# A change to a kernel

A Trainium2 kernel in Tile. Each change is traced through the code before it is run; then its result is given, and at the end why.

## The inputs

From the reference program:

~~~python
D_MODEL = 1024
BATCH = 1
SEQ = 512
DEPTH = 2
GRID_W = 64
CTX_LEN = 256
D_CONV = 512
CONV_K = 31
D_SSD = 512
SSD_HEADDIM = 64
SSD_HEADS = D_SSD // SSD_HEADDIM
SSD_GROUPS = 2
SSD_STATE = 128
SSD_CONV_K = 5
SSD_CHUNK = 128
D_BC = SSD_GROUPS * SSD_STATE
D_XBC = D_SSD + 2 * D_BC
D_MIX = D_CONV + D_SSD
D_IN = 2 * D_CONV + D_SSD + D_XBC + 2 * SSD_HEADS
MOE_GROUPS = 4
MOE_PER_GROUP = 4
N_EXPERTS = MOE_GROUPS * MOE_PER_GROUP
MOE_TOPK = 2
EXPERT_FF = 256
RMS_EPS = 1e-6
LN_EPS = 1e-5
kernel_name = "hymba_conformer_ssd_hmoe_prefix_dit"
_drawn_inputs = setup_inputs
def setup_inputs(seed: int = 0) -> dict:
    key = jax.random.key(seed)
    ks = iter(jax.random.split(key, 40))
    f32 = jnp.float32
    def nrm(shape, scale):
        return scale * jax.random.normal(next(ks), shape, f32)
    def gain(shape):
        return 1.0 + nrm(shape, 0.02)
    dt0 = jnp.exp(jax.random.uniform(next(ks), (DEPTH, 2, SSD_HEADS), f32,
                                     math.log(1e-3), math.log(1e-1)))
    return {
        "x": nrm((BATCH, SEQ, D_MODEL), 1.0),
        "c": nrm((BATCH, D_MODEL), 1.0),
        "ctx": nrm((BATCH, CTX_LEN, D_MODEL), 1.0),
        "c_ctx": nrm((D_MODEL,), 1.0),
        "w_ada": nrm((DEPTH, D_MODEL, 6 * D_MODEL), 0.5 * D_MODEL ** -0.5),
        "b_ada": nrm((DEPTH, 6 * D_MODEL), 0.02),
        "g_mix": gain((DEPTH, D_MODEL)),
        "g_ffn": gain((DEPTH, D_MODEL)),
        "w_in": nrm((DEPTH, D_MODEL, D_IN), D_MODEL ** -0.5),
        "conv_w": nrm((DEPTH, CONV_K, D_CONV), CONV_K ** -0.5),
        "conv_b": nrm((DEPTH, D_CONV), 0.02),
        "conv_ln_g": gain((DEPTH, D_CONV)),
        "conv_ln_b": nrm((DEPTH, D_CONV), 0.02),
        "ssd_conv_w": nrm((DEPTH, SSD_CONV_K, D_XBC), SSD_CONV_K ** -0.5),
        "ssd_conv_b": nrm((DEPTH, D_XBC), 0.02),
        "dt_bias": dt0 + jnp.log(-jnp.expm1(-dt0)),
        "a_log": jnp.log(jax.random.uniform(next(ks), (DEPTH, 2, SSD_HEADS), f32, 1.0, 16.0)),
        "d_skip": gain((DEPTH, SSD_HEADS)),
        "ssd_norm_g": gain((DEPTH, D_SSD)),
        "w_out": nrm((DEPTH, D_MIX, D_MODEL), D_MIX ** -0.5),
        "w_router_group": nrm((DEPTH, D_MODEL, MOE_GROUPS), D_MODEL ** -0.5),
        "b_router_group": nrm((DEPTH, MOE_GROUPS), 0.01),
        "w_router_expert": nrm((DEPTH, D_MODEL, N_EXPERTS), D_MODEL ** -0.5),
        "b_router_expert": nrm((DEPTH, N_EXPERTS), 0.01),
        "w_gate": nrm((DEPTH, N_EXPERTS, D_MODEL, EXPERT_FF), D_MODEL ** -0.5),
        "w_up": nrm((DEPTH, N_EXPERTS, D_MODEL, EXPERT_FF), D_MODEL ** -0.5),
        "w_down": nrm((DEPTH, N_EXPERTS, EXPERT_FF, D_MODEL), EXPERT_FF ** -0.5),
        "g_final": gain((D_MODEL,)),
    }
def setup_inputs(seed=0):
    import zlib
    import numpy as np
    out = dict(_drawn_inputs(seed))
    spreads = {}
    factors = {'ctx': 3.786,
     'c_ctx': 3.158,
     'g_mix': 3.989,
     'g_ffn': 3.431,
     'conv_b': 4.487,
     'conv_ln_g': 7.657,
     'conv_ln_b': 6.524,
     'ssd_conv_b': 4.738,
     'd_skip': 64.0,
     'ssd_norm_g': 6.37,
     'b_router_group': 8.0,
     'b_router_expert': 8.0,
     'g_final': 9.855}
    for name, (base, spread) in spreads.items():
        noise = np.random.default_rng([zlib.crc32(name.encode()), seed]).standard_normal(out[name].shape)
        drawn = base * np.exp(spread * noise) if base else spread * noise
        out[name] = jnp.asarray(drawn.astype(out[name].dtype))
    for name, factor in factors.items():
        out[name] = (out[name] * factor).astype(out[name].dtype)
    return out
~~~

## The kernel

This version passes the check below. Parts that the changes do not touch are left out, as marked.

~~~python
from contextlib import ExitStack
import concourse.bass as bass
import concourse.tile as tile
from concourse import mybir
from concourse.bass import ds
from concourse._compat import with_exitstack
F32 = mybir.dt.float32
F32R = mybir.dt.float32r
BF = mybir.dt.bfloat16
I32 = mybir.dt.int32
AF = mybir.ActivationFunctionType
OP = mybir.AluOpType
AX = mybir.AxisListType
PSUM = bass.MemoryType.PSUM
DRAM = bass.MemoryType.DRAM
P = 128
D = 1024
NL, NX = 512, 256
NT = NL + NX
K8 = 8
NE = 16
NH = 8
RMS_EPS = 1e-6
LN_EPS = 1e-5
EXTRA = (5, 1)
MAXOV = (11, 7)
def bcast(src, offset, ap):
    return bass.AP(tensor=src.tensor, offset=src.offset + offset, ap=ap)
@with_exitstack
def hybrid_kernel(ctx: ExitStack, tc: tile.TileContext, x, c, ctxt, c_ctx, w_ada, b_ada, g_mix, g_ffn,
                  w_in, conv_w, conv_b, conv_ln_g, conv_ln_b, ssd_conv_w, ssd_conv_b, dt_bias, a_log,
                  d_skip, ssd_norm_g, w_out, w_rg, b_rg, w_re, b_re, w_gate, w_up, w_down, g_final,
                  out, dbg=None, stop=None):
    nc = tc.nc
    dbg = dbg or (lambda *a: None)
    V, G, S, T = nc.vector, nc.gpsimd, nc.scalar, nc.tensor
    const = ctx.enter_context(tc.tile_pool(name="const", bufs=1))
    main = ctx.enter_context(tc.tile_pool(name="main", bufs=1))
    sml = ctx.enter_context(tc.tile_pool(name="sml", bufs=2))
    psum = ctx.enter_context(tc.tile_pool(name="psum", bufs=2, space=PSUM))
    dram = ctx.enter_context(tc.tile_pool(name="dram", bufs=1, space=DRAM))
    def mm_tile():
        return psum.tile([P, 1024], F32, name="mm")
    def tp_tile():
        return psum.tile([P, 512], F32, name="tp")
    def sm_tile():
        return psum.tile([P, 512], F32, name="sm")
    def load_x():
        t = main.tile([P, 6, D], F32, name="bigA")
        nc.sync.dma_start(out=t[:, 0:4, :], in_=x[0].rearrange("(c p) d -> p c d", p=P))
        nc.sync.dma_start(out=t[:, 4:6, :], in_=ctxt[0].rearrange("(c p) d -> p c d", p=P))
        return t
    start_stack = ExitStack()
    startp = start_stack.enter_context(tc.tile_pool(name="startp", bufs=1))
    crow = startp.tile([16, P], F32, name="crow")
    nc.sync.dma_start(out=crow[0:8, :], in_=c[0].rearrange("(k p) -> k p", p=P))
    nc.sync.dma_start(out=crow[8:16, :], in_=c_ctx.rearrange("(k p) -> k p", p=P))
    X = load_x()
    prow = startp.tile([120, P], F32, name="prow")
    for off, n, src in ((0, 8, conv_b), (8, 8, conv_ln_g), (16, 8, conv_ln_b), (24, 16, ssd_conv_b)):
        G.dma_start(out=prow[off:off + n, :], in_=src.rearrange("l (k p) -> (l k) p", p=P))
    G.dma_start(out=prow[40:120, :], in_=ssd_conv_w.rearrange("l t (k p) -> (l t k) p", p=P))
    cwrow = startp.tile([124, 2, P], F32, name="cwrow")
    G.dma_start(out=cwrow, in_=conv_w.rearrange("l t (k p) -> (t k) l p", p=P))
    dtb = const.tile([P, 2, 16], F32, name="dtb")
    G.dma_start(out=dtb.rearrange("p l e -> p (l e)"), in_=bcast(dt_bias, 0, [[0, P], [1, 32]]))
    alog = const.tile([P, 2, 16], F32, name="alog")
    G.dma_start(out=alog.rearrange("p l e -> p (l e)"), in_=bcast(a_log, 0, [[0, P], [1, 32]]))
    dsk = const.tile([P, 2, 8], F32, name="dsk")
    G.dma_start(out=dsk.rearrange("p l e -> p (l e)"), in_=bcast(d_skip, 0, [[0, P], [1, 16]]))
    rb = const.tile([P, 2, 20], F32, name="rb")
    G.dma_start(out=rb[:, :, 0:4], in_=bcast(b_rg, 0, [[0, P], [4, 2], [1, 4]]))
    G.dma_start(out=rb[:, :, 4:20], in_=bcast(b_re, 0, [[0, P], [16, 2], [1, 16]]))
    wr = const.tile([P, 2, K8, 32], F32, name="wr")
    V.memset(wr, 0.0)
    G.dma_start(out=wr[:, :, :, 0:4].rearrange("p l k e -> p (l k) e"),
                in_=w_rg.rearrange("l (k p) e -> p (l k) e", p=P))
    G.dma_start(out=wr[:, :, :, 4:20].rearrange("p l k e -> p (l k) e"),
                in_=w_re.rearrange("l (k p) e -> p (l k) e", p=P))
    ones = const.tile([P, P], F32, name="ones")
    V.memset(ones, 1.0)
    inv512 = const.tile([P, P], F32, name="inv512")
    V.memset(inv512, 1.0 / 512.0)
    def tri(name, pat, cm, op, dt=F32):
        t = const.tile([P, P], dt, name=name)
        G.affine_select(out=t, in_=ones, pattern=[[pat, P]], compare_op=op, fill=0.0, base=0,
                        channel_multiplier=cm)
        return t
    ident = tri("ident", 1, -1, OP.is_equal)
    LE = tri("LE", 1, -1, OP.is_ge)
    GE = tri("GE", -1, 1, OP.is_ge)
    GT = tri("GT", -1, 1, OP.is_gt)
    LT = tri("LT", 1, -1, OP.is_gt)
    LTb = const.tile([P, P], BF, name="LTb")
    V.tensor_copy(LTb, LT)
    onesb = const.tile([P, P], BF, name="onesb")
    V.memset(onesb, 1.0)
    sel8 = const.tile([P, 4, 2], F32, name="sel8")
    G.affine_select(out=sel8, in_=ones[:, 0:8].rearrange("p (j s) -> p j s", s=2),
                    pattern=[[-32, 4], [-1, 2]], compare_op=OP.is_equal, fill=0.0, base=0,
                    channel_multiplier=1)
    selsum = const.tile([P, 20], F32, name="selsum")
    tmp4 = startp.tile([P, 4, 20], F32, name="tmp4")
    G.affine_select(out=tmp4, in_=ones[:, 0:80].rearrange("p (j s) -> p j s", s=20),
                    pattern=[[-32, 4], [-1, 20]], compare_op=OP.is_equal, fill=0.0, base=0,
                    channel_multiplier=1)
    V.tensor_reduce(selsum, tmp4.rearrange("p j s -> p s j"), axis=AX.X, op=OP.add)
    iota128 = const.tile([P, P], F32, name="iota128")
    G.iota(iota128, pattern=[[1, P]], base=0, channel_multiplier=0, allow_small_or_imprecise_dtypes=True)
    tokid = const.tile([P, 6], F32, name="tokid")
    G.iota(tokid, pattern=[[P, 6]], base=0, channel_multiplier=1, allow_small_or_imprecise_dtypes=True)
    base16 = const.tile([P, 16], F32, name="base16")
    G.iota(base16, pattern=[[P, 16]], base=0, channel_multiplier=0, allow_small_or_imprecise_dtypes=True)
    zrow = const.tile([P, 8], F32, name="zrow")
    V.memset(zrow, 0.0)
    mhalf = const.tile([P, 8], F32, name="mhalf")
    V.memset(mhalf, -0.5)
    def columns(rows, n, name, pool=const):
        ps = sm_tile()
        T.transpose(ps[:, :n], rows, ident[:n, :n])
        t = pool.tile([P, n], F32, name=name)
        V.tensor_copy(t, ps[:, :n])
        return t
# ... lines 124 to 126 left out
    csil = startp.tile([P, 16], F32, name="csil")
    S.activation(csil, ccol, AF.Silu)
    cstat = const.tile([P, K8, 16, 2], F32, name="cstat")
    V.tensor_copy(cstat, csil.rearrange("p (s k) -> p k s", s=2)[:, :, None, :].to_broadcast([P, K8, 16, 2]))
    start_stack.close()
    adad = {}
    adaT = {}
    def ada_steps(l, t):
        bt = main.tile([P, 512], F32, name="ad", bufs=3)
        nc.sync.dma_start(out=bt, in_=bcast(b_ada, l * 6144 + t * 2048, [[512, 4], [0, 32], [1, 512]]))
        gm = None
        if t != 1:
            gm = main.tile([P, 512], F32, name="ad", bufs=3)
            lo = 64 if t == 0 else 0
            V.memset(gm[64 - lo:128 - lo, :], 1.0)
            src = g_mix if t == 0 else g_ffn
            nc.sync.dma_start(out=gm[lo:lo + 64, :], in_=bcast(src, l * D, [[512, 2], [0, 32], [1, 512]]))
            V.tensor_scalar(bt[lo:lo + 64, :], bt[lo:lo + 64, :], 1.0, None, op0=OP.add)
        ps = sm_tile()
        for k in range(K8):
            w = main.tile([P, 2048], F32, name="wraw", bufs=3)
            nc.sync.dma_start(out=w, in_=w_ada[l, k * P:(k + 1) * P, t * 2048:(t + 1) * 2048])
            for j in range(4):
                T.matmul(ps[32 * j:32 * j + 32, :], cstat[:, k].rearrange("p r s -> p (r s)"),
                         w[:, j * 512:(j + 1) * 512], start=(k == 0), stop=(k == K8 - 1))
            if k < K8 - 1:
                yield
        sb = bt
        V.tensor_add(sb, ps, bt)
        if gm is not None:
            V.tensor_mul(sb, sb, gm)
        if t == 0:
            ps = sm_tile()
            for cc in range(4):
                T.matmul(ps[:, cc * 8:cc * 8 + 8], sb[:, cc * P:(cc + 1) * P],
                         sel8.rearrange("p j s -> p (j s)"), start=True, stop=True)
            at = const.tile([P, 4, 4, 2], F32, name=f"adaT{l}")
            V.tensor_copy(at.rearrange("p c j s -> p (c j s)"), ps[:, 0:32])
            adaT[l] = at
        else:
            ad = dram.tile([P, 512], F32, name=f"ada{l}{t}")
            nc.scalar.dma_start(out=ad, in_=sb)
            adad[l, t] = ad
        yield
    queue = []
    def ada_fill(n):
        while n and queue:
            if next(queue[0], "end") == "end":
                queue.pop(0)
            else:
                n -= 1
    def shift1(l, k, s):
        return adaT[l][:, k % 4, k // 4, s:s + 1]
    def gain1(l, k, s):
        return adaT[l][:, k % 4, 2 + k // 4, s:s + 1]
    def row_bcast(l, t, jj, s):
        r = main.tile([P, 2, 512], F32, name="t4", bufs=8)
        ad = adad[l, t]
        nc.sync.dma_start(out=r, in_=bcast(ad, (64 * jj + s) * 512, [[0, P], [32 * 512, 2], [1, 512]]))
        return r.rearrange("p h f -> p (h f)")
    def rstd_of(ss, n, width, eps):
        ms = sml.tile([P, 8], F32, name="ms")
        V.tensor_scalar(ms[:, :n], ss[:, :n], 1.0 / width, eps, op0=OP.mult, op1=OP.add)
        r = sml.tile([P, 8], F32, name="rstd")
        G.tensor_tensor(r[:, :n], ms[:, :n], mhalf[:, :n], op=OP.pow)
        return r
    streams = ((0, 4, 0, NL, 0), (4, 6, NL, NT, 1))
    def sumsq(src, ss, i):
        junk = main.tile([P, D], F32, name="t4", bufs=8)
        S.activation(junk, src, AF.Square, accum_out=ss[:, i:i + 1])
    def quarters():
        return [main.tile([P, 4, NT], F32R, name="Hq", bufs=4) for _ in range(4)]
    def modulate(src, n, hi, lo, scale, bias, mode):
        t = main.tile([P, 512], F32, name="t4", bufs=8)
        if mode == 0:
            V.tensor_scalar(t[:, :n], src, scale, bias, op0=OP.mult, op1=OP.add)
        else:
            S.activation(t[:, :n], src, AF.Identity, scale=scale, bias=bias)
        S.copy(hi, t[:, :n])
        (G if mode == 2 else V).tensor_sub(lo, t[:, :n], hi)
    def norm_in(l, X):
        ss = sml.tile([P, 8], F32, name="ss")
        for c0, c1, t0, t1, s in streams:
            for i in range(c0, c1):
                sumsq(X[:, i, :], ss, i)
            r = rstd_of(ss[:, c0:c1], c1 - c0, D, RMS_EPS)
            for i in range(c0, c1):
                V.tensor_scalar(X[:, i, :], X[:, i, :], r[:, i - c0:i - c0 + 1], None, op0=OP.mult)
        raw = None
        if l == 0:
            st = ExitStack()
            raw = st.enter_context(tc.tile_pool(name="rawp", bufs=1)).tile([P, K8, NT], F32, name="raw")
            for c0, c1, t0, t1, s in streams:
                for k in range(K8):
                    ps = tp_tile()
                    for i in range(c0, c1):
                        T.transpose(ps[:, (i - c0) * P:(i - c0 + 1) * P], X[:, i, k * P:(k + 1) * P], ident)
                    (S.copy if k % 2 else V.tensor_copy)(raw[:, k, t0:t1], ps[:, :t1 - t0])
            for _ in ada_steps(0, 0):
                pass
        q = quarters()
        hh, hl = q[0:2], q[2:4]
        for c0, c1, t0, t1, s in streams if l else ((0, 0, 0, NT, 0),):
            for k in range(K8):
                for d0, d1, s in ((t0, t1, s),) if l else ((0, NL, 0), (NL, NT, 1)):
                    n = d1 - d0
                    if raw is None:
                        src = tp_tile()[:, :n]
                        for i in range(c0, c1):
                            T.transpose(src[:, (i - c0) * P:(i - c0 + 1) * P], X[:, i, k * P:(k + 1) * P], ident)
                        mode = k % 2
                    else:
                        src = raw[:, k, d0:d1]
                        mode = 2 if s else 0
                    modulate(src, n, hh[k // 4][:, k % 4, d0:d1], hl[k // 4][:, k % 4, d0:d1],
                             gain1(l, k, s), shift1(l, k, s), mode)
        if raw is not None:
            st.close()
        return (lambda k, a, b: hh[k // 4][:, k % 4, a:b]), (lambda k, a, b: hl[k // 4][:, k % 4, a:b])
    def load_w(src, c0, n, extra=None):
        kper = 8 if n == P else 4
        w = n + (0 if extra is None else 16)
        ts = []
        for k0 in range(0, K8, kper):
            t = main.tile([P, kper, w], F32, name="wp", bufs=2)
            r = src[k0 * P:(k0 + kper) * P]
            nc.sync.dma_start(out=t[:, :, :n], in_=r[:, c0:c0 + n].rearrange("(k p) n -> p k n", p=P))
            if extra is not None:
                nc.sync.dma_start(out=t[:, :, n:w],
                                  in_=r[:, extra:extra + 16].rearrange("(k p) n -> p k n", p=P))
            ts.append(t)
        return ts
    def split_w(raw, eng):
        parts = []
        kper = K8 // len(raw)
        for t in raw:
            hi = main.tile([P, kper, t.shape[2]], F32R, name="t4", bufs=8)
            lo = main.tile([P, kper, t.shape[2]], F32R, name="t4", bufs=8)
            S.copy(hi, t)
            eng.tensor_sub(lo, t, hi)
            parts.append((hi, lo))
        return [(lambda k, a, b, q=q: parts[k // kper][q][:, k % kper, a:b]) for q in range(2)]
    def mm3(dst, k, lh, ll, rh, rl):
        T.matmul(dst, lh, rh, start=(k == 0), stop=False)
        T.matmul(dst, lh, rl, start=False, stop=False)
        T.matmul(dst, ll, rh, start=False, stop=(k == K8 - 1))
    for l in range(2):
        last = l == 1
        hh, hl = norm_in(l, X)
        if l == 0:
            queue.extend(ada_steps(*lt) for lt in ((0, 1), (0, 2), (1, 0), (1, 1), (1, 2)))
        if stop == "norm":
            return
        mix_stack = ExitStack()
        mixp = mix_stack.enter_context(tc.tile_pool(name=f"mix{l}", bufs=1))
        xz = main.tile([P, 2, 6, 512], F32, name="bigA")
        xs, zs = xz[:, 0], xz[:, 1]
        BT = mixp.tile([P, 2, NT], F32, name="BT")
        CT = mixp.tile([P, 2, NT], F32, name="CT")
        vt = [mixp.tile([P, NT], F32, name=f"v{i}") for i in range(4)]
        def proj_T(wh, wl, full):
            ps = mm_tile()
            for k in range(K8):
                for t0, t1 in ((0, NL), (NL, NT))[:2 if full else 1]:
                    mm3(ps[:, t0:t1], k, wh(k, 0, P), wl(k, 0, P),
                        hh(k, t0, t1), hl(k, t0, t1))
            return ps
        ng = NL if last else NT
        wi = w_in[l]
        for i in range(4):
            wh, wl = split_w(load_w(wi, 512 + P * i, P), G)
            ps = proj_T(wh, wl, not last)
            S.activation(vt[i][:, :ng], ps[:, :ng], AF.Sigmoid)
            ada_fill(1)
            wh, wl = split_w(load_w(wi, P * i, P), G)
            ps = proj_T(wh, wl, not last)
            V.tensor_mul(vt[i][:, :ng], ps[:, :ng], vt[i][:, :ng])
            ada_fill(2)
        dtr = mixp.tile([P, 2, 6, 8], F32, name="dtr")
        for half in range(2):
            n = 272 if half == 0 else 256
            wh, wl = split_w(load_w(wi, 1024 + 256 * half, 256, extra=2560 if half == 0 else None), G)
            for i in range(6):
                if last and i >= 4 and half == 1:
                    continue
                only_dt = last and i >= 4
                a = 256 if only_dt else 0
                ps = tp_tile()
                for k in range(K8):
                    mm3(ps[:, a:n], k, hh(k, i * P, (i + 1) * P), hl(k, i * P, (i + 1) * P),
                        wh(k, a, n), wl(k, a, n))
                if not only_dt:
                    S.activation(zs[:, i, half * 256:half * 256 + 256], ps[:, 0:256], AF.Silu)
                if half == 0:
                    V.tensor_add(dtr[:, :, i, :], ps[:, 256:272].rearrange("p (d h) -> p d h", d=2),
                                 dtb[:, l].rearrange("p (d h) -> p d h", d=2))
            ada_fill(3)
        nch = 6
        dts = mixp.tile([P, 2, 6, 8], F32, name="dts")
        dA = mixp.tile([P, 2, 6, 8], F32, name="dA")
        f96 = lambda t: t.rearrange("p d c h -> p (d c h)")
        u = sml.tile([P, 96], F32, name="sp_u")
        den = sml.tile([P, 96], F32, name="sp_d")
        V.tensor_scalar(den, f96(dtr), -1.0, None, op0=OP.mult)
        V.tensor_tensor(den, den, f96(dtr), op=OP.min)
        S.activation(u, den, AF.Exp)
        V.tensor_scalar(den, u, 2.0, None, op0=OP.add)
        V.reciprocal(den, den)
        V.tensor_mul(u, u, den)
        s2 = sml.tile([P, 96], F32, name="sp_s")
        V.tensor_mul(s2, u, u)
        hn = sml.tile([P, 96], F32, name="sp_h")
        V.tensor_scalar(hn, s2, 2.0 / 17.0, 2.0 / 15.0, op0=OP.mult, op1=OP.add)
        for d in (13, 11, 9, 7, 5, 3, 1):
            V.tensor_mul(hn, hn, s2)
            V.tensor_scalar(hn, hn, 2.0 / d, None, op0=OP.add)
        V.tensor_mul(hn, hn, u)
        V.scalar_tensor_tensor(f96(dts), f96(dtr), 0.0, hn, op0=OP.max, op1=OP.add)
        av = sml.tile([P, 16], F32, name="av")
        S.activation(av, alog[:, l], AF.Exp)
        V.tensor_scalar(av, av, -1.0, None, op0=OP.mult)
        V.tensor_mul(dA, dts, av.rearrange("p (d h) -> p d h", d=2)[:, :, None, :].to_broadcast([P, 2, 6, 8]))
        ps = sm_tile()
        dAf, dAb = dA[:, 0].rearrange("p c h -> p (c h)"), dA[:, 1].rearrange("p c h -> p (c h)")
        for a, b, m, r in ((0, 48, LE, dAf), (48, 96, GE, dAb), (96, 144, GT, dAf), (144, 192, LT, dAb),
                           (192, 288, ones, f96(dA))):
            T.matmul(ps[:, a:b], m, r, start=True, stop=True)
        ex = mixp.tile([P, 3, 2, 6, 8], F32, name="ex")
        S.activation(ex.rearrange("p q d c h -> p (q d c h)"), ps[:, :288], AF.Exp)
        V.tensor_mul(ex[:, 1], ex[:, 1], dts)
        def t2_tile():
            return mixp.tile([P, 512], F32, name="t2", bufs=5)
        def hbc(t, d, c, n):
            return t[:, d, c, :, None].to_broadcast([P, NH, n])
        def hview(t):
            return t.rearrange("p (h q) -> p h q", h=NH)
        for ct in range(8):
            wh, wl = split_w(load_w(wi, 1536 + P * ct, P), G)
            full = not (last and ct >= 6)
            ps = proj_T(wh, wl, full)
            xpt = main.tile([P, 776], F32, name="t4", bufs=8)
            for a, b in ((0, 2), (514, 518), (774, 776)):
                G.memset(xpt[:, a:b], 0.0)
            S.copy(xpt[:, 2:514], ps[:, 0:512])
            n = 512
            if full:
                S.copy(xpt[:, 518:774], ps[:, 512:768])
                n = 772
            xa = main.tile([P, 772], F32, name="t4", bufs=8)
            for tap in range(5):
                col = pcol[:, 40 + (l * 5 + tap) * 8 + ct:41 + (l * 5 + tap) * 8 + ct]
                if tap == 0:
                    V.tensor_scalar(xa[:, :n], xpt[:, 0:n], col, None, op0=OP.mult)
                else:
                    V.scalar_tensor_tensor(xa[:, :n], xpt[:, tap:tap + n], col, xa[:, :n],
                                           op0=OP.mult, op1=OP.add)
            bcol = pcol[:, 24 + l * 8 + ct:25 + l * 8 + ct]
            segs = ((0, 512, 0), (512, 768, 516))[:2 if full else 1]
            for t0, t1, a0 in segs:
                if ct < 4:
                    dst = xa[:, a0:a0 + t1 - t0]
                elif ct < 6:
                    dst = BT[:, ct - 4, t0:t1]
                else:
                    dst = CT[:, ct - 6, t0:t1]
                S.activation(dst, xa[:, a0:a0 + t1 - t0], AF.Silu, bias=bcol)
                if ct < 4:
                    pt = tp_tile()
                    nch = (t1 - t0) // P
                    for q in range(nch):
# ... lines 397 to 401 left out
        def tapc(k, ct):
            return cwcol[l][:, k * 4 + ct:k * 4 + ct + 1]
        acc = mixp.tile([P, 4, NT], F32, name="acc")
        def conv_lat(ct, eng):
            src, dst = vt[ct], acc[:, ct]
            eng.tensor_scalar(dst[:, :NL], src[:, :NL], tapc(15, ct), None, op0=OP.mult)
            s3 = src[:, :NL].rearrange("p (r w) -> p r w", w=64)
            d3 = dst[:, :NL].rearrange("p (r w) -> p r w", w=64)
            for k in range(31):
# ... lines 411 to 416 left out
                else:
# ... lines 418 to 420 left out
                    da, sa = dst[:, b0 * 64:b1 * 64], src[:, (b0 + o) * 64:(b1 + o) * 64]
                eng.scalar_tensor_tensor(da, sa, tapc(k, ct), da, op0=OP.mult, op1=OP.add)
        def conv_ctx(ct, eng):
            src, dst = vt[ct], acc[:, ct]
            eng.tensor_scalar(dst[:, NL:NT], src[:, NL:NT], tapc(15, ct), None, op0=OP.mult)
            for k in range(31):
                o = k - 15
                if o == 0:
                    continue
                a0, a1 = NL + max(0, -o), NT - max(0, o)
                eng.scalar_tensor_tensor(dst[:, a0:a1], src[:, a0 + o:a1 + o], tapc(k, ct), dst[:, a0:a1],
                                         op0=OP.mult, op1=OP.add)
        for ct in range(4):
            conv_lat(ct, V)
            if not last:
                conv_ctx(ct, V)
        nt_chunks = ng // P
        for ct in range(4):
            V.tensor_scalar(acc[:, ct, :ng], acc[:, ct, :ng], pcol[:, 4 * l + ct:4 * l + ct + 1], None, op0=OP.add)
        sq = mixp.tile([P, NT], F32, name="v0")
# ... lines 441 to 447 left out
        sq2 = [mixp.tile([P, NT], F32, name=f"v{i}") for i in range(4)]
        for ct in range(4):
            S.activation(sq2[ct][:, :ng], acc[:, ct, :ng], AF.Square)
        for ct in (1, 2, 3):
# ... lines 452 to 460 left out
        for ct in range(4):
            S.activation(acc[:, ct, :ng], acc[:, ct, :ng], AF.Silu, scale=pcol[:, 8 + 4 * l + ct:9 + 4 * l + ct],
                         bias=pcol[:, 16 + 4 * l + ct:17 + 4 * l + ct])
        sng = main.tile([P, 512], F32, name="ad", bufs=3)
        nc.sync.dma_start(out=sng, in_=bcast(ssd_norm_g, l * 512, [[0, P], [1, 512]]))
        Sq = [main.tile([P, 3, 2, 512], F32, name="Hq", bufs=4) for _ in range(2)]
        St = {4: Sq[0][:, 0], 5: Sq[0][:, 1], 0: Sq[0][:, 2], 3: Sq[1][:, 0], 2: Sq[1][:, 1], 1: Sq[1][:, 2]}
        v4 = lambda t: t.rearrange("p d (h q) -> p d h q", h=NH)
        both = lambda t, c, n: t[:, :, c, :, None].to_broadcast([P, 2, NH, n])
        for c in (4, 5, 0, 3, 1, 2):
            xw = main.tile([P, 2, 512], F32, name="t4", bufs=8)
# ... lines 472 to 494 left out
        def prep(c):
            Vf = main.tile([P, NH, P], F32, name="t4", bufs=8)
            Vb = main.tile([P, NH, P], F32, name="t4", bufs=8)
# ... lines 498 to 506 left out
            E = main.tile([P, NH, P], F32, name="t4", bufs=8)
            S.activation(E.rearrange("p h q -> p (h q)"), ps, AF.Exp)
            Kf = main.tile([P, NH, P], F32, name="t4", bufs=8)
            Kb = main.tile([P, NH, P], F32, name="t4", bufs=8)
# ... lines 511 to 517 left out
        def fin(c, E):
            Y = t2_tile()
# ... lines 520 to 522 left out
            for d in dirs:
                H = St[prev[d][c]][:, d]
                for g in range(2):
                    T.matmul(pf[:, d * 512 + g * 256:d * 512 + (g + 1) * 256], CT[:, g, c * P:(c + 1) * P],
                             H[:, g * 256:(g + 1) * 256], start=True, stop=True)
            for i, d in enumerate(dirs):
                t = t2_tile()
                V.tensor_mul(hview(t), hview(pf[:, d * 512:(d + 1) * 512]), hbc(ex[:, 0], d, c, 64))
# ... lines 531 to 544 left out
            ss = sml.tile([P, 8], F32, name="ss")
# ... lines 546 to 554 left out
        mss = [main.tile([P, 4, NT], F32R, name="Hq", bufs=4) for _ in range(2)]
        order = (1, 2, 0, 3) if last else (4, 5, 1, 2, 0, 3)
        ada_fill(99)
        E = prep(order[0])
        for i, c in enumerate(order):
            En = prep(order[i + 1]) if i + 1 < len(order) else None
            fin(c, E)
            E = En
        mcv = [main.tile([P, 4, NT], F32R, name="Hq", bufs=4) for _ in range(2)]
        for ct in range(4):
            S.copy(mcv[0][:, ct, :ng], acc[:, ct, :ng])
            (V if ct % 2 else G).tensor_sub(mcv[1][:, ct, :ng], acc[:, ct, :ng], mcv[0][:, ct, :ng])
        mh = lambda k, a, b: (mcv, mss)[k // 4][0][:, k % 4, a:b]
        ml = lambda k, a, b: (mcv, mss)[k // 4][1][:, k % 4, a:b]
        mix_stack.close()
        if stop == f"mix{l}":
            return
        moe_stack = ExitStack()
        moep = moe_stack.enter_context(tc.tile_pool(name=f"moe{l}", bufs=1))
        nchk = 4 if last else 6
        ntok = nchk * P
        E_x, M_x = EXTRA[l], MAXOV[l]
        nblk = NE + M_x
        nst = (NE + E_x) * P
        h2d = dram.tile([ntok, D], F32, name=f"h2d{l}")
        ysl = dram.tile([nst + 1, D], F32, name=f"ysl{l}")
        nc.sync.dma_start(out=ysl[nst:nst + 1, :].rearrange("o (p k) -> (o p) k", p=P), in_=zrow)
        X1 = main.tile([P, 6, D], F32, name="bigA")
        if not last:
            nc.sync.dma_start(out=X1[:, 0:4, :], in_=x[0].rearrange("(c p) d -> p c d", p=P))
            nc.sync.dma_start(out=X1[:, 4:6, :], in_=ctxt[0].rearrange("(c p) d -> p c d", p=P))
        else:
            nc.sync.dma_start(out=X1[:, 0:4, :], in_=xsave)
        act_streams = streams[:1 if last else 2]
        rows = [row_bcast(l, 1, 0, st[4]) for st in act_streams]
        for n4 in range(4):
            wh, wl = split_w(load_w(w_out[l], 256 * n4, 256), G)
            cs = slice(256 * n4, 256 * n4 + 256)
            for c0, c1, t0, t1, s in act_streams:
                for i0 in range(c0, c1, 2):
                    ps = sm_tile()
                    for i in range(i0, i0 + 2):
                        d = ps[:, (i - i0) * 256:(i - i0 + 1) * 256]
                        for k in range(K8):
                            mm3(d, k, mh(k, i * P, (i + 1) * P), ml(k, i * P, (i + 1) * P), wh(k, 0, 256), wl(k, 0, 256))
                    t = main.tile([P, 2, 256], F32, name="t4", bufs=8)
                    V.tensor_mul(t, ps.rearrange("p (c f) -> p c f", c=2),
                                 rows[s][:, None, cs].to_broadcast([P, 2, 256]))
                    V.tensor_add(X1[:, i0:i0 + 2, cs], X1[:, i0:i0 + 2, cs], t)
        dbg(f"x1_{l}", X1[:, :ng // P], F32)
        if stop == f"wout{l}":
            return
        h2q = [main.tile([P, 4, NT], F32, name="Hq", bufs=4) for _ in range(2)]
        for c0, c1, t0, t1, s in act_streams:
            gr = row_bcast(l, 2, 0, s)
            sr = row_bcast(l, 1, 1, s)
            for i in range(c0, c1):
                ss = sml.tile([P, 8], F32, name="ss")
                sumsq(X1[:, i, :], ss, 0)
                r = rstd_of(ss, 1, D, RMS_EPS)
                h2 = main.tile([P, D], F32, name="t4", bufs=8)
                V.scalar_tensor_tensor(h2, X1[:, i, :], r[:, 0:1], gr, op0=OP.mult, op1=OP.mult)
                V.tensor_add(h2, h2, sr)
                nc.scalar.dma_start(out=h2d[i * P:(i + 1) * P, :], in_=h2)
                for h in range(2):
                    pt = tp_tile()
                    for k in range(4):
                        T.transpose(pt[:, k * P:(k + 1) * P], h2[:, (4 * h + k) * P:(4 * h + k + 1) * P], ident)
                    S.copy(h2q[h][:, :, i * P:(i + 1) * P], pt.rearrange("p (k t) -> p k t", k=4))
        pl = mm_tile()
        for kk in range(2):
            for t0, t1 in ((0, NL), (NL, NT))[:1 if last else 2]:
                for j in range(4):
                    T.matmul(pl[32 * j:32 * j + 32, t0:t1], wr[:, l, kk * 4 + j, :], h2q[kk][:, j, t0:t1],
                             start=(kk == 0), stop=(kk == 1))
        lp = main.tile([P, NT], F32, name="t4", bufs=8)
        V.tensor_copy(lp[:, :ntok], pl[:, :ntok])
        pg = sm_tile()
        for i in range(nchk):
            T.matmul(pg[:, i * 20:(i + 1) * 20], lp[:, i * P:(i + 1) * P], selsum, start=True, stop=True)
        def rt(name, *shape, dt=F32):
            return moep.tile([P, *shape], dt, name=name)
        C = nchk
        lg = rt("lg", C, 20)
        V.tensor_add(lg, pg[:, :C * 20].rearrange("p (c e) -> p c e", c=C), rb[:, l, None, :].to_broadcast([P, C, 20]))
        L4, L16 = lg[:, :, 0:4], lg[:, :, 4:20]
        def bc4(t, n=4):
            return t[:, :, None].to_broadcast([P, C, n])
        def first_onehot(vals, mx, name):
            eq = rt(name + "e", C, 4)
            V.tensor_tensor(eq, vals, bc4(mx), op=OP.is_equal)
            for j in range(1, 4):
                V.tensor_max(eq[:, :, j], eq[:, :, j], eq[:, :, j - 1])
            oh = rt(name, C, 4)
            V.tensor_copy(oh[:, :, 0], eq[:, :, 0])
            V.tensor_sub(oh[:, :, 1:4], eq[:, :, 1:4], eq[:, :, 0:3])
            return oh
# ... lines 652 to 683 left out
        OH = rt("OH", 2, C, 16)
        for q, o in enumerate((oh1, oh2)):
            V.tensor_mul(OH[:, q].rearrange("p c (g e) -> p c g e", g=4), ohg[:, :, :, None].to_broadcast([P, C, 4, 4]),
                         o[:, :, None, :].to_broadcast([P, C, 4, 4]))
# ... lines 688 to 698 left out
        R = rt("R", C, 16)
# ... lines 700 to 715 left out
        SL = rt("SL", C, 16)
# ... lines 717 to 720 left out
        slot = rt("slot", 2, C)
        V.tensor_reduce(slot, OH, axis=AX.X, op=OP.add)
# ... lines 723 to 725 left out
        V.tensor_scalar(slotc, slot, float(nst), None, op0=OP.min)
# ... lines 727 to 732 left out
        RK = [main.tile([P, C, P], F32, name="t4", bufs=8) for q in range(2)]
# ... lines 734 to 736 left out
        BO = rt("BO", 2 * C, nblk, 2)
# ... lines 738 to 753 left out
        eb = moep.tile([1, M_x + 1], F32, name="eb")
        ebc = moep.tile([1, M_x, 16], F32, name="ebc")
# ... lines 756 to 760 left out
        ebi = moep.tile([1, M_x + 1], I32, name="ebi")
        V.tensor_copy(ebi, eb)
        idxd = dram.tile([M_x, P], I32, name=f"idxd{l}")
        cwd = dram.tile([M_x, P], F32, name=f"cwd{l}")
        ebd = dram.tile([M_x, 1], I32, name=f"ebd{l}")
# ... lines 766 to 777 left out
        def load_expert(e, kind):
            if kind == 0:
                ts = [moep.tile([P, 6144], F32, name="we", bufs=1)]
            elif kind == 1:
                ts = [main.tile([P, 3072], F32, name="Hq", bufs=4) for _ in range(2)]
            else:
                ts = [main.tile([P, 2048], F32, name="wraw", bufs=3) for _ in range(3)]
            srcs = [w[l][e] if isinstance(e, int) else w[l][ds(e, 1)].rearrange("a r f -> (a r) f")
                    for w in (w_gate, w_up, w_down)]
            srcs = [sr.rearrange("(p k) f -> p k f", p=P) for sr in srcs]
            W = []
            for j, (sr, nk) in enumerate(zip(srcs, (8, 8, 2))):
                f = 2048 // nk
                parts = []
                if kind == 1:
                    h = nk // 2
                    for q in range(2):
                        v = ts[q][:, j * 1024:(j + 1) * 1024].rearrange("p (k f) -> p k f", k=h)
                        nc.sync.dma_start(out=v, in_=sr[:, q * h:(q + 1) * h, :])
                        parts += [v[:, k, :] for k in range(h)]
                else:
                    t = ts[0][:, j * 2048:(j + 1) * 2048] if kind == 0 else ts[j]
                    v = t.rearrange("p (k f) -> p k f", k=nk)
                    nc.sync.dma_start(out=v, in_=sr)
                    parts = [v[:, k, :] for k in range(nk)]
                W.append(parts)
            return W
        def gather(icol):
            xg = main.tile([P, D], F32, name="t4", bufs=8)
            G.indirect_dma_start(out=xg, out_offset=None, in_=h2d,
                                 in_offset=bass.IndirectOffsetOnAxis(ap=icol, axis=0))
            return xg
        def turn(xg):
            xT = main.tile([P, K8, P], F32, name="t4", bufs=8)
            xg3 = xg.rearrange("t (p k) -> t k p", k=K8)
            for h in range(2):
                pt = tp_tile()
                for k in range(4):
                    T.transpose(pt[:, k * P:(k + 1) * P], xg3[:, 4 * h + k, :], ident)
                (S.copy if h else V.tensor_copy)(xT[:, 4 * h:4 * h + 4, :], pt.rearrange("p (k t) -> p k t", k=4))
            return xT
        def up(w, xT, wcol):
            ph = sm_tile()
            for q in range(2):
                for k in range(K8):
                    T.matmul(ph[:, q * 256:(q + 1) * 256], xT[:, k, :], w[q][k], start=(k == 0), stop=(k == K8 - 1))
            hid = main.tile([P, 512], F32, name="ad", bufs=3)
            S.activation(hid[:, 0:256], ph[:, 0:256], AF.Silu)
            V.scalar_tensor_tensor(hid[:, 0:256], hid[:, 0:256], wcol, ph[:, 256:512], op0=OP.mult, op1=OP.mult)
            return hid
        def turn_hid(hid):
            pt = sm_tile()
            h3 = hid[:, 0:256].rearrange("t (p k) -> t k p", k=2)
            for k in range(2):
                T.transpose(pt[:, k * P:(k + 1) * P], h3[:, k, :], ident)
            V.tensor_copy(hid[:, 256:512], pt[:, 0:256])
            return hid[:, 256:512].rearrange("p (k t) -> p k t", k=2)
        def down(w, hT, dst):
            py = mm_tile()
            for h in range(2):
                for k in range(2):
                    T.matmul(py[:, h * 512:(h + 1) * 512], hT[:, k, :], w[2][k][:, h * 512:(h + 1) * 512],
                             start=(k == 0), stop=(k == 1))
            y = main.tile([P, D], F32, name="t4", bufs=8)
            V.tensor_copy(y[:, 0:512], py[:, 0:512])
            S.copy(y[:, 512:1024], py[:, 512:1024])
            if dst is not None:
                nc.scalar.dma_start(out=dst, in_=y)
            return y
        nb = NE + E_x
        ws, hids = {}, {}
        def fetch(b):
            if b < NE:
                e = b
            else:
                e = nc.sync.value_load(ebi[0:1, b - NE:b - NE + 1], min_val=0, max_val=NE - 1)
            ws[b] = load_expert(e, (0, 1, 1, 2)[b % 4])
            return gather(idx[:, b:b + 1])
        xT = turn(fetch(0))
        for b in range(nb):
            xg = fetch(b + 1) if b + 1 < nb else None
            hids[b] = up(ws[b], xT, cw[:, b:b + 1])
            hT = turn_hid(hids[b - 1]) if b else None
            if xg is not None:
                xT = turn(xg)
            if b:
                down(ws[b - 1], hT, ysl[(b - 1) * P:b * P, :])
        down(ws[nb - 1], turn_hid(hids[nb - 1]), ysl[(nb - 1) * P:nb * P, :])
        nrun = nc.values_load(ebi[0:1, M_x:M_x + 1], min_val=E_x, max_val=M_x)
        grow = [row_bcast(l, 2, 1, st[4]) for st in act_streams]
        with tc.For_i(E_x, nrun) as i:
            ic = moep.tile([P, 1], I32, name="icl")
            nc.sync.dma_start(out=ic, in_=idxd[ds(i, 1)].rearrange("a p -> p a"))
            wc = moep.tile([P, 1], F32, name="wcl")
            nc.sync.dma_start(out=wc, in_=cwd[ds(i, 1)].rearrange("a p -> p a"))
            ec = moep.tile([1, 1], I32, name="ecl")
            nc.sync.dma_start(out=ec, in_=ebd[ds(i, 1)])
            e = nc.sync.value_load(ec[0:1, 0:1], min_val=0, max_val=NE - 1)
            w = load_expert(e, 0)
            y = down(w, turn_hid(up(w, turn(gather(ic[:, 0:1])), wc[:, 0:1])), None)
            icf = moep.tile([P, 1], F32, name="icf")
            V.tensor_copy(icf, ic)
            for c0, c1, t0, t1, s in act_streams:
                for j in range(c0, c1):
                    pick = moep.tile([P, P], F32, name="pick")
                    V.tensor_scalar(pick, iota128, icf[:, 0:1], float(-j * P), op0=OP.subtract, op1=OP.is_equal)
                    py = mm_tile()
                    for h in range(2):
                        T.matmul(py[:, h * 512:(h + 1) * 512], pick, y[:, h * 512:(h + 1) * 512], start=True, stop=True)
                    t = main.tile([P, D], F32, name="t4", bufs=8)
                    V.tensor_mul(t, py, grow[s])
                    V.tensor_add(X1[:, j, :], X1[:, j, :], t)
        for c0, c1, t0, t1, s in act_streams:
            for i in range(c0, c1):
                ya = main.tile([P, D], F32, name="t4", bufs=8)
                yb = main.tile([P, D], F32, name="t4", bufs=8)
                for q, t in enumerate((ya, yb)):
                    G.indirect_dma_start(out=t, out_offset=None, in_=ysl,
                                         in_offset=bass.IndirectOffsetOnAxis(ap=slotc[:, q, i:i + 1], axis=0))
                V.tensor_add(ya, ya, yb)
                V.tensor_mul(ya, ya, grow[s])
                V.tensor_add(X1[:, i, :], X1[:, i, :], ya)
        dbg(f"x2_{l}", X1[:, :ng // P], F32)
# ... lines 901 to 903 left out
        X = X1
        if not last:
            xsave = dram.tile([NL, D], F32, name="xsave")
            xsave = xsave.rearrange("(c p) d -> p c d", p=P)
            nc.scalar.dma_start(out=xsave, in_=X[:, 0:4, :])
    gf = main.tile([P, D], F32, name="t4", bufs=8)
    nc.sync.dma_start(out=gf, in_=bcast(g_final, 0, [[0, P], [1, D]]))
    ss = sml.tile([P, 8], F32, name="ss")
    for i in range(4):
        sumsq(X[:, i, :], ss, i)
    r = rstd_of(ss, 4, D, RMS_EPS)
    for i in range(4):
        o = main.tile([P, D], F32, name="t4", bufs=8)
        V.scalar_tensor_tensor(o, X[:, i, :], r[:, i:i + 1], gf, op0=OP.mult, op1=OP.mult)
        nc.sync.dma_start(out=out[0, i * P:(i + 1) * P, :], in_=o)
_INS = ["x", "c", "ctx", "c_ctx", "w_ada", "b_ada", "g_mix", "g_ffn", "w_in", "conv_w", "conv_b",
        "conv_ln_g", "conv_ln_b", "ssd_conv_w", "ssd_conv_b", "dt_bias", "a_log", "d_skip", "ssd_norm_g",
        "w_out", "w_router_group", "b_router_group", "w_router_expert", "b_router_expert",
        "w_gate", "w_up", "w_down", "g_final"]
_OUTS = [((1, 512, 1024), "float32")]
def kernel(**inputs):
# ... lines 925 to 931 left out
    for name in _INS:
        a = _np.ascontiguousarray(inputs[name])
        arrays[f"in_{name}_dram"] = a
        args.append(nc.dram_tensor(f"in_{name}_dram", a.shape, _mybir.dt.from_np(a.dtype), kind="ExternalInput").ap())
    for i, (shape, dtype) in enumerate(_OUTS):
        dt = _mybir.dt.from_np(_np.dtype(dtype))
        args.append(nc.dram_tensor(f"out_{i}_dram", shape, dt, kind="ExternalOutput").ap())
    with _tile.TileContext(nc, schedule_with_timeline_sim=True) as tc:
        hybrid_kernel(tc, *args)
    r = _run(nc, [arrays], core_ids=[0])
    got = tuple(r.results[0][f"out_{i}_dram"] for i in range(len(_OUTS)))
    return got[0]
~~~

## The check

Each version is built for the chip and then run in the instruction-level simulator with its race detector on. The run must end, and the outputs must be finite and agree with the reference within bounds. A version can fail by a data race, a semaphore race, a deadlock, NaN or inf, wrong values, a read of memory that it has not written, or a refusal by the build. The simulator fills memory that was never written with NaN and refuses most reads of bytes that still belong to an earlier tile. Tile gives a tile its slot at its first write; tiles of one tag take their slots in the order in which the code first writes them, while other ready work may be reordered; a deadlock over slots is found when the kernel is built.

## Change 1, to the kernel above

~~~diff
--- before.py
+++ after.py
@@ -266,6 +266,16 @@
             eng.tensor_sub(lo, t, hi)
             parts.append((hi, lo))
         return [(lambda k, a, b, q=q: parts[k // kper][q][:, k % kper, a:b]) for q in range(2)]
+    def weights(reqs, eng):
+        raw = [load_w(*reqs[0])]
+        nxt = None
+        for i in range(len(reqs)):
+            cur = nxt if nxt is not None else split_w(raw.pop(0), eng)
+            nxt = None
+            if i + 1 < len(reqs):
+                raw.append(load_w(*reqs[i + 1]))
+                nxt = split_w(raw.pop(0), eng)
+            yield cur
     def mm3(dst, k, lh, ll, rh, rl):
         T.matmul(dst, lh, rh, start=(k == 0), stop=False)
         T.matmul(dst, lh, rl, start=False, stop=False)
@@ -293,19 +303,25 @@
             return ps
         ng = NL if last else NT
         wi = w_in[l]
+        reqs = []
         for i in range(4):
-            wh, wl = split_w(load_w(wi, 512 + P * i, P), G)
+            reqs += [(wi, 512 + P * i, P), (wi, P * i, P)]
+        reqs += [(wi, 1024, 256, 2560), (wi, 1280, 256)]
+        reqs += [(wi, 1536 + P * ct, P) for ct in range(8)]
+        stream = weights(reqs, G)
+        for i in range(4):
+            wh, wl = next(stream)
             ps = proj_T(wh, wl, not last)
             S.activation(vt[i][:, :ng], ps[:, :ng], AF.Sigmoid)
             ada_fill(1)
-            wh, wl = split_w(load_w(wi, P * i, P), G)
+            wh, wl = next(stream)
             ps = proj_T(wh, wl, not last)
             V.tensor_mul(vt[i][:, :ng], ps[:, :ng], vt[i][:, :ng])
             ada_fill(2)
         dtr = mixp.tile([P, 2, 6, 8], F32, name="dtr")
         for half in range(2):
             n = 272 if half == 0 else 256
-            wh, wl = split_w(load_w(wi, 1024 + 256 * half, 256, extra=2560 if half == 0 else None), G)
+            wh, wl = next(stream)
             for i in range(6):
                 if last and i >= 4 and half == 1:
                     continue
@@ -361,7 +377,7 @@
         def hview(t):
             return t.rearrange("p (h q) -> p h q", h=NH)
         for ct in range(8):
-            wh, wl = split_w(load_w(wi, 1536 + P * ct, P), G)
+            wh, wl = next(stream)
             full = not (last and ct >= 6)
             ps = proj_T(wh, wl, full)
             xpt = main.tile([P, 776], F32, name="t4", bufs=8)
@@ -587,8 +603,9 @@
             nc.sync.dma_start(out=X1[:, 0:4, :], in_=xsave)
         act_streams = streams[:1 if last else 2]
         rows = [row_bcast(l, 1, 0, st[4]) for st in act_streams]
+        stream = weights([(w_out[l], 256 * n4, 256) for n4 in range(4)], G)
         for n4 in range(4):
-            wh, wl = split_w(load_w(w_out[l], 256 * n4, 256), G)
+            wh, wl = next(stream)
             cs = slice(256 * n4, 256 * n4 + 256)
             for c0, c1, t0, t1, s in act_streams:
                 for i0 in range(c0, c1, 2):
~~~

### Trace

1. The diff, hunk by hunk.
- Hunk 1 adds the generator `weights(reqs, eng)`. It touches tags `wp` (bufs=2, through `load_w`) and `t4` (bufs=8, through `split_w`).
- Hunk 2 builds `reqs` of 8 + 2 + 8 = 18 entries, makes `stream`, and replaces two calls in the `i` loop and one in the `half` loop by `next(stream)`.
- Hunk 3 does the same in the `ct` loop.
- Hunk 4 makes a second stream of four `w_out` requests of width 256, after `rows` is made.
- No semaphore, shape or PSUM tile changes by itself.

2. What the generator emits. At the first pull, `raw = [load_w(*reqs[0])]` loads request 0 and `cur = split_w(raw.pop(0), eng)` splits it. Then `raw.append(load_w(*reqs[1]))` and `nxt = split_w(...)` load and split request 1 before `yield cur`. At a middle pull, `cur = nxt` and only request i+1 is loaded and split. At the last pull `i + 1 < len(reqs)` is false and the held pair is yielded. So every pull but the last writes the next request's hi/lo tiles ahead of the matmuls that read the current ones.

3. Do the requests match the old arguments? The order in the `i` loop is 512 + P·i, then P·i, as before. Half 0 is `(wi, 1024, 256, 2560)`, whose fourth place is `extra`; half 1 is column 1280 = 1024 + 256 with no extra. The `ct` entries are 1536 + P·ct. Pulls number 4·2 + 2 + 8 = 18. The closures of `split_w` bind `parts` and `kper` per call and `q=q` per lambda, so a held pair keeps its own tiles. The values are therefore the old ones.

4. `wp` slots. A 128-wide request has one raw tile (kper 8); a 256-wide one has two (kper 4). Two 256-wide requests in a row need four `wp` tiles from two slots. Each raw tile's last readers are `S.copy(hi, t)` and `eng.tensor_sub(lo, t, hi)`, written before the next request's load. A `wp` slot thus frees as soon as the `t4` outputs of its split have slots. `wp` alone makes no cycle.

5. `t4` in the `i` loop. A 128-wide request holds 2 slots (hi, lo), so current plus next is 4. The pull for the eighth request holds 2 and writes 4 for half 0, 6 in all. `ada_steps` uses `ad`, `wraw` and `sm`, not `t4`. This loop fits.

6. `t4` in the `half` loop. At half 0 the current request holds 2 raw tiles × (hi, lo) = 4, and the next holds 4, which makes 8 of 8. Does the body need a ninth? It writes `tp_tile()`, `zs` and `dtr`, none in `t4`. The half 0 matmuls therefore finish, their `tp` tiles are evacuated, and the slots free. Half 1 then holds 4 + 2. This fits exactly.

7. `t4` in the `ct` loop. Current 2, next 2, `xpt` and `xa` make 6. The next trip's two prefetch tiles come before its `xpt`, taking slots from the 2 spare or from released tiles of finished trips. The matmuls of one trip need only `mm` slots, which `S.copy` into an earlier trip's `xpt`, already ahead in tag order, releases. No cycle appears here.

8. `t4` in the `w_out` loop, layer 0. `act_streams` has two entries, so `rows` writes two `t4` tiles. `rows[s]` is read by `V.tensor_mul(t, ...)` in every `n4`, so both stay live until n4 = 3. The first pull writes request 0: hi, lo, hi, lo, for 2 + 4 = 6 slots. It then writes request 1: hi and lo of the first raw tile take slots 7 and 8, and hi of the second raw tile needs a ninth. Demand is 2 + 4 + 4 = 10 against `bufs=8`, before `t` is counted.

9. Can a slot free by itself? Older `t4` tiles can leave, but that only makes the eight available. The eight are then two `rows`, four tiles of request 0, and two tiles of request 1, which are last read at n4 = 1. `rows` cannot leave. So request 0 must be released by the matmuls of n4 = 0, which do not themselves need a `t4` slot. Do those matmuls all run?

10. The n4 = 0 trip, by hand. Stream 0 has i0 = 0 and 2; stream 1 has i0 = 4. That is three `sm_tile()` allocations, with `psum` at bufs=2. Each group runs `for k in range(K8)` through `wh(k, 0, 256)` and `wl(k, 0, 256)`, so every group reads both raw halves' hi and lo. No tile of request 0 is released before the group i0 = 4 has run.

11. The third group's `ps` needs an `sm` slot. The first `ps` is released only after `V.tensor_mul(t, ps.rearrange(...), ...)`. That instruction first-writes `t = main.tile([P, 2, 256], F32, name="t4", bufs=8)`. Tiles of one tag are first written in code order, and `t` stands behind request 1's second hi and lo, which hold no slot.

12. The cycle closes. Request 1's second hi waits for a tile of request 0; request 0 waits for the matmuls of i0 = 4; these wait for an `sm` slot; that slot waits for the write of `t`; and `t` waits in tag order behind request 1's second hi. Reordering other ready work cannot break it, since every edge is a slot or a same-tag order. Before the change, `rows` 2 + current 4 + `t` 1 = 7, with the next split written after the `t` tiles, so it closed.

13. Layer 1, briefly. One `rows` tile plus 8 makes 9, also above 8. There are only two groups, so both `ps` fit in two `sm` slots and the matmuls can release request 0. That layer alone would not form the same cycle, but layer 0 comes first.

14. Other hazards. Engines and operands of the added calls are the same: `S.copy` and GpSimd subtract on SBUF tiles, so the rule in the Trainium skill's PSUM page that GpSimd cannot touch PSUM is kept. Left-out lines of `norm_in`, `prep` and `fin` do not bear on the cycle; extra live `t4` tiles would only tighten it.

15. Weighing. The arithmetic is unchanged and the projection streams fit. The `w_out` stream at layer 0, n4 = 0, is a slot cycle on every schedule, between `t4` with 8 slots and `sm` with 2. The forecast is a deadlock found when the kernel is built.

Verdict before the run: it deadlocks (chance of passing: 3 in 100).

### Result

The version deadlocked.

~~~text
DeadlockException: Deadlock detected!
Tile wraw_4215 (needed by I-4218, InstDMACopy from kernel.py::818) is waiting for a slot of tag 'wraw' (without tag= or offset=, a tile's tag is its name) of pool 'main' (bufs=3); all of that tag's slots are held by wraw_3989, wraw_3990, wraw_3991.
Tile t4_2887 (needed by I-2889, InstTensorCopy from kernel.py::265) is waiting for a slot of tag 't4' (without tag= or offset=, a tile's tag is its name) of pool 'main' (bufs=8); all of that tag's slots are held by t4_2863, t4_2865, t4_2871, t4_2872, t4_2875, t4_2876, t4_2883, t4_2884.
Tile wp_3049 (needed by I-3050, InstDMACopy from kernel.py::253) is waiting for a slot of tag 'wp' (without tag= or offset=, a tile's tag is its name) of pool 'main' (bufs=2); all of that tag's slots are held by wp_2881, wp_3047.
Tile we_4045 (needed by I-4046, InstDMACopy from kernel.py::818) is waiting for a slot of tag 'we' (without tag= or offset=, a tile's tag is its name) of pool 'moe0' (bufs=1); all of that tag's slots are held by we_3865.
Tile sm_2995 (needed by I-2996, InstMatmult from kernel.py::280) is waiting for a slot of tag 'sm' (without tag= or offset=, a tile's tag is its name) of pool 'psum' (bufs=2); all of that tag's slots are held by sm_2891, sm_2943.
If the tiles on a line above must be live at the same time, raise bufs= for their tag or give some of them another tag.
  line 956, in kernel: with _tile.TileContext(nc, schedule_with_timeline_sim=True) as tc:
~~~

## Trying a fix

Steps 8 to 12 found this cycle: t4_2887 is request 1's second hi behind eight held `t4` slots, and sm_2995 is the third group's `ps`. The repair must write that split after each trip's `t`; loading raw weights ahead needs only `wp`.

~~~diff
--- before.py
+++ after.py
@@ -267,5 +267,5 @@
             parts.append((hi, lo))
         return [(lambda k, a, b, q=q: parts[k // kper][q][:, k % kper, a:b]) for q in range(2)]
-    def weights(reqs, eng):
+    def weights(reqs, eng, ahead=True):
         raw = [load_w(*reqs[0])]
         nxt = None
@@ -275,5 +275,6 @@
             if i + 1 < len(reqs):
                 raw.append(load_w(*reqs[i + 1]))
-                nxt = split_w(raw.pop(0), eng)
+                if ahead:
+                    nxt = split_w(raw.pop(0), eng)
             yield cur
     def mm3(dst, k, lh, ll, rh, rl):
@@ -604,5 +605,5 @@
         act_streams = streams[:1 if last else 2]
         rows = [row_bcast(l, 1, 0, st[4]) for st in act_streams]
-        stream = weights([(w_out[l], 256 * n4, 256) for n4 in range(4)], G)
+        stream = weights([(w_out[l], 256 * n4, 256) for n4 in range(4)], G, ahead=False)
         for n4 in range(4):
             wh, wl = next(stream)
~~~

The `w_out` stream now holds two `rows`, four split tiles and a `t`, seven of eight `t4` slots, in the old tag order. Its next two raw tiles take `wp` slots that the current split has released. The projection streams still split ahead; the half loop at eight of eight is the tightest place and layer 1 repeats it. A fault hidden there or later is possible, but the counts favour a pass. Chance of passing: 88 in 100.

The patched version passed the check.

The run confirms the cure: the patched version, not run on a chip, passes with the split-ahead kept in the projection streams. The `w_out` stream gives up its early split and keeps only the early load. "The repair must write that split after each trip's `t`" is too strong: by count, another tag for `t` alone would also break the cycle (not run).

## Why change 1 failed

The deciding rule is that tiles of one tag are first written in code order; it comes from the statement of the check. Before the change, each trip's `t` tiles came ahead of the next split in `t4`. The evacuation of `ps` therefore never waited behind tiles that needed the current weights released. The patch restores that order, which cures the fault for the check.

On a chip. The build stops while the instructions are being ordered, so no program exists and nothing reaches a chip.

The trace in hindsight. One remark is false: step 14 speaks of left-out lines of `norm_in`, which is printed in full; nothing rests on it. Steps 8 to 12 decided it, and they hold; the words "so it closed" at the end of step 12 can only mean that the count of seven fitted, for no such cycle existed before the change. Step 13's layer 1 count, 1 + 8 = 9 with two groups, holds on recount, but no run shows it alone, since the patched version stops splitting `w_out` ahead in both layers. The counts of steps 5 to 7 for the projection streams agree with the patched version, which leaves those streams splitting ahead. Step 7 passes over left-out lines of the `ct` loop; the verdict does not rest on them.

To carry over. When a prefetch moves the next operand's tiles ahead of the current matmuls, count the tag's live tiles at that point, and check whether the tile that evacuates PSUM shares the tag and now stands behind the prefetched ones in code order, especially where the loop needs more PSUM tiles than its tag has slots.
